# A change to a kernel

A Trainium2 kernel in Tile for eight cores. Each change is traced through the code before it is run; then its result is given, and at the end why.

## The inputs

From the reference program:

~~~python
D_MODEL = 1024
BATCH = 1
SEQ = 512
DEPTH = 1
PLE_DIM = 256
GRID_W = 64
ATTN_HEAD_DIM = 64
ATTN_HEADS = (D_MODEL // 2) // ATTN_HEAD_DIM
ATTN_KV_HEADS = ATTN_HEADS // 4
RET_HEAD_DIM = 128
RET_HEADS = (D_MODEL // 2) // RET_HEAD_DIM
ATTN_Q_W = ATTN_HEADS * ATTN_HEAD_DIM
ATTN_KV_W = ATTN_KV_HEADS * ATTN_HEAD_DIM
RET_W = RET_HEADS * RET_HEAD_DIM
IN_SPLITS = (ATTN_Q_W, ATTN_KV_W, ATTN_KV_W, RET_W, RET_W, RET_W, RET_W, D_MODEL, D_MODEL)
IN_W = ATTN_Q_W + 2 * ATTN_KV_W + 4 * RET_W + 2 * D_MODEL
D_FF = 4 * D_MODEL
Q_BLOCK = 128
RET_CHUNK = 128
ROPE_THETA = 10000.0
NORM_EPS = 1e-6
GN_EPS = 1e-5
kernel_name = "hybrid_gqa_retention_gated_encoder"
_drawn_inputs = setup_float32
def setup_float32(seed: int = 0) -> dict:
    key = jax.random.key(0)
    ks = jax.random.split(key, 20)
    f32 = jnp.float32
    def w(k, shape, fan_in):
        return jax.random.normal(k, shape, f32) * (fan_in ** -0.5)
    def gain(k, shape):
        return 1.0 + 0.05 * jax.random.normal(k, shape, f32)
    gamma0 = 1.0 - 2.0 ** (-5.0 - jnp.arange(RET_HEADS, dtype=f32))
    logit0 = jnp.log(gamma0) - jnp.log1p(-gamma0)
    decay_logit = logit0[None, None, :] + 0.05 * jax.random.normal(ks[5], (DEPTH, 2, RET_HEADS), f32)
    return {
        "x": jax.random.normal(ks[0], (BATCH, SEQ, D_MODEL), f32),
        "p": jax.random.normal(ks[1], (DEPTH, BATCH, SEQ, PLE_DIM), f32),
        "mix_norm": gain(ks[2], (DEPTH, D_MODEL)),
        "w_in": w(ks[3], (DEPTH, D_MODEL, IN_W), D_MODEL),
        "attn_q_norm": gain(ks[4], (DEPTH, ATTN_HEAD_DIM)),
        "attn_k_norm": gain(ks[6], (DEPTH, ATTN_HEAD_DIM)),
        "ret_decay_logit": decay_logit,
        "ret_norm_gain": gain(ks[7], (DEPTH, RET_W)),
        "w_attn_o": w(ks[8], (DEPTH, ATTN_Q_W, D_MODEL), ATTN_Q_W),
        "w_ret_o": w(ks[9], (DEPTH, RET_W, D_MODEL), RET_W),
        "w_out": w(ks[10], (DEPTH, D_MODEL, D_MODEL), D_MODEL),
        "mlp_norm": gain(ks[11], (DEPTH, D_MODEL)),
        "w_up": w(ks[12], (DEPTH, D_MODEL, D_FF), D_MODEL),
        "w_down": w(ks[13], (DEPTH, D_FF, D_MODEL), D_FF),
        "ple_norm": gain(ks[14], (DEPTH, D_MODEL)),
        "w_ple_gate": w(ks[15], (DEPTH, D_MODEL, D_MODEL), D_MODEL),
        "w_ple": w(ks[16], (DEPTH, PLE_DIM, D_MODEL), PLE_DIM),
        "final_norm": gain(ks[17], (D_MODEL,)),
    }
def setup_float32(seed=0):
    import zlib
    import numpy as np
    out = dict(_drawn_inputs(seed))
    spreads = {}
    factors = {'attn_q_norm': 8.0, 'attn_k_norm': 8.0, 'ret_norm_gain': 3.557, 'ple_norm': 27.29}
    for name, (base, spread) in spreads.items():
        noise = np.random.default_rng([zlib.crc32(name.encode()), seed]).standard_normal(out[name].shape)
        drawn = base * np.exp(spread * noise) if base else spread * noise
        out[name] = __import__('jax').numpy.asarray(drawn.astype(out[name].dtype))
    for name, factor in factors.items():
        out[name] = (out[name] * factor).astype(out[name].dtype)
    return out
def setup_inputs():
    return {k: jnp.asarray(v).astype(jnp.bfloat16) for k, v in setup_float32(0).items()}
~~~

## The kernel

This version passes the check below. Parts that the changes do not touch are left out, as marked.

~~~python
import ml_dtypes
import numpy as np
import concourse.bass as bass
from concourse import mybir
from concourse.kernels.custom_comms.operand import DstId, remote_transfer
from concourse.libnrt import PhysicalAddress, get_dma_mask_from_physical, logical_to_physical_core_id
G8 = [list(range(8))]
BF = mybir.dt.bfloat16
F32 = mybir.dt.float32
AF = mybir.ActivationFunctionType
ALU = mybir.AluOpType
AX = mybir.AxisListType
CORES = ("core_a", "core_b", "hbm")
def input_shard_spec():
    return {
        "p": (None, None, CORES, None),
        "w_up": (None, None, CORES),
        "w_down": (None, CORES, None),
    }
def _rope(head_dim):
    n = head_dim // 4
    freqs = (10000.0 ** (-np.arange(n, dtype=np.float32) / n)).astype(np.float32)
    row = np.repeat(np.arange(8, dtype=np.float32), 64)
    col = np.tile(np.arange(64, dtype=np.float32), 8)
    ang = np.concatenate([row[:, None] * freqs, col[:, None] * freqs], -1)
    return np.cos(ang).astype(np.float32), np.sin(ang).astype(np.float32)
def _tables():
    ca, sa = _rope(64)
    cr, sr = _rope(128)
    ta = np.stack([ca, sa], 1).reshape(4, 128, 2, 32).transpose(1, 0, 2, 3)
    tr = np.stack([cr, sr], 1)
    tk = np.zeros((2, 128, 4, 2, 64), np.float32)
    tk[0] = (tr * 128 ** -0.25).reshape(4, 128, 2, 64).transpose(1, 0, 2, 3)
    tk[1, :, :, 0] = 1.0
    off = np.zeros((2, 128, 1), np.float32)
    off[1] = 256.0
    bf = ml_dtypes.bfloat16
    return np.ascontiguousarray(ta.reshape(128, 256)), tk.reshape(256, 512).astype(bf), off.reshape(256, 1)
def kernel(tc, ins, outs):
    nc = tc.nc
    out = outs[0]
    ta_d, tk_d, off_d = [nc.inline_tensor(t, name=n) for t, n in zip(_tables(), ("tab_a", "tab_k", "tab_off"))]
    w_in = ins["w_in"]
    with tc.sbuf_pool(name="sb", bufs=1) as sb, tc.psum_pool(name="psp", bufs=8) as pp, \
            tc.manual_schedule(engines={mybir.EngineType.PE, mybir.EngineType.Activation, mybir.EngineType.DVE, mybir.EngineType.SP, mybir.EngineType.Pool}):
        SHARE = {"rl": "xn", "distl": "xn", "dn": "hT", "mA": "qa", "mB": "qb",
                 "sm": "CT", "x1p": "ST", "yf": "junk1", "sq3": "junk0", "esb": "dw", "gt": "dist", "outn": "thg", "gp": "gsl"}
        def T(shape, dt, name):
            return sb.tile(shape, dt, name=name, tag=SHARE.get(name, name))
        def PS(shape, dt, name):
            return pp.tile(shape, dt, name=name, tag="ps")
# ... lines 52 to 56 left out
        ZP = [(0, 1), (1, 1), (2, 2), (4, 2), (6, 2)]
        z_rx = [T([128, 8, n, 64], BF, f"z_rx{i}") for i, (_, n) in enumerate(ZP)]
        ZK = [(i, j) for i, (_, n) in enumerate(ZP) for j in range(n)]
        PIECES = [(0, 2), (2, 2), (4, 2), (6, 1), (7, 1)]
        m_rx = [T([128, 8, n, 64], BF, f"m_rx{i}") for i, (_, n) in enumerate(PIECES)]
        out_rx = T([128, 8, 512], BF, "out_rx")[:]
        shared = [t[:] for t in (kv_rx, qg_rx, *g_rxs, oT_rx, ry_rx, *z_rx, *m_rx)] + [out_rx]
        ones = T([128, 128], BF, "ones")
        nc.vector.memset(ones[:], 1.0)
        wz = T([128, 512], BF, "wz")
        nc.vector.memset(wz[:], 0.0)
# ... lines 68 to 70 left out
        nc.vector.memset(out_rx, 0.0)
        ident = T([128, 128], BF, "ident")
        nc.gpsimd.affine_select(out=ident[:], in_=ones[:], compare_op=ALU.is_equal, fill=0.0, base=0,
                                pattern=[[-1, 128]], channel_multiplier=1)
        xn = T([128, 4, 1024], BF, "xn")
        gn8 = T([8, 128], BF, "gn8")
        gn16 = T([16, 128], BF, "gn16")
        nc.sync.dma_start(out=gn8[0:8, :], in_=ins["mix_norm"][0, :].rearrange("(k p) -> k p", p=128))
        for t in range(4):
            (nc.sync if t == 1 else nc.scalar).dma_start(out=xn[:, t, :], in_=ins["x"][0, t * 128:(t + 1) * 128, :])
        nc.scalar.preload_act_table_set("natural_log_exp_and_others")
        ta = T([128, 4, 2, 32], F32, "ta")
# ... lines 83 to 88 left out
        nc.sync.dma_start(out=off[:], in_=off_d[bass.ds(hf * 128, 128), :])
        def wload(dst, col, n):
            nc.sync.dma_start(out=dst, in_=w_in[0, :, bass.ds(col, n)].rearrange("(k p) n -> p k n", p=128))
        wA = T([128, 8, 192], BF, "wA")
        wload(wA[:, :, 0:64], pid * 64, 64)
        wload(wA[:, :, 64:128], kvh * 64 + 512, 64)
        wload(wA[:, :, 128:192], kvh * 64 + 640, 64)
        nc.sync.dma_start(out=ta[:], in_=ta_d[:, :].rearrange("p (a b c) -> p a b c", a=4, b=2))
        nc.sync.dma_start(out=aqk[:, 0, :], in_=ins["attn_q_norm"][0, :].partition_broadcast(128))
        nc.sync.dma_start(out=aqk[:, 1, :], in_=ins["attn_k_norm"][0, :].partition_broadcast(128))
        dl = T([128, 2], BF, "dl")
        nc.sync.dma_start(out=dl[:], in_=ins["ret_decay_logit"][0, :, bass.ds(h, 1)].rearrange("a b -> (a b)").partition_broadcast(128))
        wR = T([128, 8, 128], BF, "wR")
        wload(wR[:], h * 128 + hf * 512 + 1280, 128)
# ... lines 103 to 105 left out
        wload(wQ[:], h * 128 + hf * 1536 + 768, 128)
        wG = T([128, 8, 256], BF, "wG")
        wload(wG[:], pid * 256 + 2816, 256)
        rgn = T([128, 128], BF, "rgn")
        nc.sync.dma_start(out=rgn[:], in_=ins["ret_norm_gain"][0, bass.ds(h * 128, 128)].partition_broadcast(128))
        xo = T([64, 1024], BF, "xo")
        nc.sync.dma_start(out=xo[:], in_=ins["x"][0, bass.ds(pid * 64, 64), :])
        wao = T([128, 4, 1024], BF, "wao")
        for j in range(4):
            nc.sync.dma_start(out=wao[:, j, :], in_=ins["w_attn_o"][0, :, :].rearrange("(r j p) n -> j r p n", r=8, j=4)[j])
        wro = T([128, 4, 1024], BF, "wro")
        wout = T([128, 8, 1024], BF, "wout")
        wup = T([128, 8, 512], BF, "wup")
        wdn = T([128, 4, 1024], BF, "wdn")
        wpg = T([128, 8, 1024], BF, "wpg")
        wpl = T([128, 2, 1024], BF, "wpl")
        pn = T([64, 256], BF, "pn")
        fgb = T([2, 512], BF, "fgb")
        def kload(dst, src, i, n, gate=None):
            if gate is not None:
                nc.vector.tensor_copy(out=dst[0:1, i, 0:1], in_=gate)
            nc.sync.dma_start(out=dst[:, i:i + n, :], in_=src[0, i * 128:(i + n) * 128, :].rearrange("(k p) n -> p k n", p=128))
        def load_wout(i, gate=None):
            g, hh = i // 2, i % 2
            dst = wout[:].rearrange("p (b k g) n -> p b g k n", b=2, g=2)[:, hh, g]
            if gate is not None:
                nc.vector.tensor_copy(out=dst[0:1, 0, 0:1], in_=gate)
            nc.sync.dma_start(out=dst, in_=ins["w_out"][0].rearrange("(b k g p) n -> b g p k n", b=2, g=2, p=128)[hh, g])
        nc.gpsimd.dma_start(out=fgb[:], in_=ins["final_norm"][:].rearrange("(c d) -> c d", c=2))
        for i, n in enumerate(("mlp_norm", "ple_norm")):
            nc.gpsimd.dma_start(out=gn16[i * 8:8 + i * 8, :], in_=ins[n][0, :].rearrange("(k p) -> k p", p=128))
        mhalf = T([128, 64], F32, "mhalf")
        nc.gpsimd.memset(mhalf[:], -0.5)
        def rsqrt_pool(dst, src, n, p=128):
            nc.gpsimd.tensor_tensor(out=dst, in0=src, in1=mhalf[0:p, 0:n], op=ALU.pow)
        def rsqrt_act(dst, src, scale):
            nc.scalar.activation(out=dst, in_=src, func=AF.Ln, scale=scale, bias=eps[:, 0:1])
            nc.scalar.activation(out=dst, in_=dst, func=AF.Exp, scale=-0.5)
        dist = T([128, 640], F32, "dist")
        nc.gpsimd.iota(dist[:], pattern=[[1, 640]], base=-384, channel_multiplier=-1, allow_small_or_imprecise_dtypes=True)
        vv = T([128, 4, 65], BF, "vv")
        nc.gpsimd.memset(vv[:, :, 64:65], 1.0)
        qkT = T([65, 2, 512], BF, "qkT")
        nc.gpsimd.memset(qkT[64:65, 1, :], 1.0)
        def warm(n):
            pw = PS([128, 512], F32, "warm_ps")
            for i in range(n):
                nc.tensor.matmul(pw[:], ones[:], wz[:], start=True, stop=True)
        warm(7)
        with tc.collective(replica_groups=G8, shared_outs=shared, sems=6 + 5 + len(PIECES) + 4) as cc:
            sems = list(cc.sems)
            def send(dst, src, **kw):
                s = sems.pop(0)
                inc = cc.remote_dma_broadcast_einops(dst, src, remote_sem=s, **kw)
                cc.wait_inc(s, inc, acquire=[dst])
            def p2p(acquire, inc, targets):
                sem = sems.pop(0)
                for arm in tc.SwitchCoreId([mybir.EngineType.Pool], n=512):
                    rank = arm.logical % 8
                    transfers = []
                    todo = targets(rank)
                    for i, (r, dst, src) in enumerate(todo):
                        to = logical_to_physical_core_id(arm.logical - rank + r, arm.node_id_4, trn_type="TRN2")
                        pa = PhysicalAddress.from_phys(to)
# ... lines 170 to 172 left out
                        mask = sum(1 << e for e in free[i * w:i * w + w])
                        transfers.append(remote_transfer(dst_ids=[DstId(rid=pa.rid, pnc=pa.pnc)], dma_engine_mask=mask, remote_sem=sem.sem, src=src, dst=dst))
                    cc.remote_dma_fused(transfers)
                cc.wait_inc(sem, inc, acquire=[acquire])
            QUARTER = [(slice(c * 64, c * 64 + 64), slice(e * 256, e * 256 + 256)) for e in range(2) for c in range(2)]
            def gather0(dst, src):
                four = [sems.pop(0) for _ in range(4)]
                for arm in tc.SwitchCoreId([mybir.EngineType.Pool], n=512):
# ... lines 181 to 185 left out
                    for i, sem in enumerate(four):
                        c2, ch = QUARTER[i]
                        cc.remote_dma(dst[c2, rank, ch], src[c2, ch], remote_sem=sem, pid=pa.pnc, routing_id=pa.rid, dma_engine_mask=mask)
                    if rank == 0:
                        for i, sem in enumerate(four):
                            c2, ch = QUARTER[i]
                            cc.wait_inc(sem, 64, acquire=[dst[c2, :, ch]])
            gf = T([128, 24], F32, "gf")
            gps = PS([128, 8], BF, "gps")
            nc.tensor.transpose(gps[:], gn8[0:8, :], ident[0:8, 0:8])
            nc.vector.tensor_copy(out=gf[:, 0:8], in_=gps[:])
            ss1 = T([128, 4], F32, "ss1")
# ... lines 198 to 200 left out
            def sq_act(t):
                nc.scalar.activation(out=junk[0][:], in_=xn[:, t, :], func=AF.Square, accum_out=ss1[:, t:t + 1])
            def sq_dve(t):
                nc.vector.scalar_tensor_tensor(out=junk[1][:], in0=xn[:, t, :], scalar=1.0, in1=xn[:, t, :], op0=ALU.mult,
                                               op1=ALU.mult, accum_out=ss1[:, t:t + 1])
            def rst(t):
                if t == 2:
                    nc.scalar.activation(out=rstd1[:, t:t + 1], in_=ss1[:, t:t + 1], func=AF.Ln, bias=eps[:, 1:2])
                    nc.scalar.activation(out=rstd1[:, t:t + 1], in_=rstd1[:, t:t + 1], func=AF.Exp, scale=-0.5)
                else:
                    nc.gpsimd.tensor_scalar(out=rstd1[:, t:t + 1], in0=ss1[:, t:t + 1], scalar1=1024e-6, scalar2=None, op0=ALU.add)
                    rsqrt_pool(rstd1[:, t:t + 1], rstd1[:, t:t + 1], 1)
            dgx = T([128, 4, 128], BF, "dgx")
            def scl(t):
                (nc.gpsimd if t < 2 else nc.vector).tensor_scalar(out=dgx[:, t], in0=ident[:], scalar1=rstd1[:, t:t + 1], scalar2=32.0, op0=ALU.mult, op1=ALU.mult)
            psX = {}
            def xT(t):
                for b in range(2):
                    ps = psX[t, b] = PS([128, 4, 128], F32, "xT_ps")
                    for k in range(4):
                        kt = b * 4 + k
                        nc.tensor.matmul(ps[:, k], xn[:, t, kt * 128:(kt + 1) * 128], dgx[:, t], start=True, stop=True)
            def xD(t):
                nc.vector.tensor_tensor(out=hT[:, 0:4, t * 128:(t + 1) * 128], in0=psX[t, 0][:], in1=gf[:, 0:4].unsqueeze(2).broadcast_to([128, 4, 128]), op=ALU.mult)
            def xA(t):
                for kt in range(4, 8):
                    nc.scalar.activation(out=hT[:, kt, t * 128:(t + 1) * 128], in_=psX[t, 1][:, kt - 4], func=AF.Copy, scale=gf[:, kt:kt + 1])
# ... lines 228 to 250 left out
            CT = T([128, 4, 2, 64], F32, "CT")
            ST = T([128, 4, 2, 64], F32, "ST")
            def tabA():
                b4 = lambda ap: ap.unsqueeze(1).broadcast_to([128, 4, 2, 32])
                g1, g2 = b4(aqk[:, :, 0:32]), b4(aqk[:, :, 32:64])
                tt = lambda i: ta[:, :, i, :].unsqueeze(2).broadcast_to([128, 4, 2, 32])
                nc.gpsimd.tensor_tensor(out=CT[:, :, :, 0:32], in0=tt(0), in1=g1, op=ALU.mult)
                nc.gpsimd.tensor_tensor(out=CT[:, :, :, 32:64], in0=tt(0), in1=g2, op=ALU.mult)
                nc.gpsimd.tensor_tensor(out=ST[:, :, :, 32:64], in0=tt(1), in1=g1, op=ALU.mult)
            def tabB():
                for i in range(2):
                    nc.vector.scalar_tensor_tensor(out=ST[:, :, i, 0:32], in0=ta[:, :, 1, :], scalar=-1.0, in1=aqk[:, i, 32:64].unsqueeze(1).broadcast_to([128, 4, 32]),
                                                   op0=ALU.mult, op1=ALU.mult)
# ... lines 264 to 271 left out
            def projA(t):
                if t % 2 == 0:
                    psA[t // 2] = PS([128, 2, 192], F32, "A_ps")
                for kt in range(8):
                    nc.tensor.matmul(psA[t // 2][:, t % 2], hT[:, kt, t * 128:(t + 1) * 128], wA[:, kt, :], start=(kt == 0), stop=(kt == 7))
            def qkA(hh):
                return psA[hh][:, :, 0:128].rearrange("p t (a d) -> p t a d", a=2)
            def statA(hh):
                nc.scalar.activation(out=sqj[:, hh * 2:hh * 2 + 2], in_=qkA(hh), func=AF.Square)
            def sumA(hh):
                s2 = slice(hh * 2, hh * 2 + 2)
                nc.vector.tensor_reduce(out=ssq[:, s2], in_=sqj[:, s2], axis=AX.X, op=ALU.add)
            def normA(hh):
                s2 = slice(hh * 2, hh * 2 + 2)
                rsqrt_act(rqk[:, s2], ssq[:, s2], 1.0 / 64)
                nc.vector.tensor_tensor(out=qn[:, s2], in0=qkA(hh), in1=rqk[:, s2].unsqueeze(3).broadcast_to([128, 2, 2, 64]), op=ALU.mult)
            def evacV(hh):
                nc.scalar.copy(out=vv[:, hh * 2:hh * 2 + 2, 0:64], in_=psA[hh][:, :, 128:192])
            def ropeA(hh):
                s2 = slice(hh * 2, hh * 2 + 2)
                nc.vector.tensor_tensor(out=qa[:, s2], in0=qn[:, s2], in1=CT[:, s2], op=ALU.mult)
                nc.vector.tensor_tensor(out=qb[:, s2, :, 0:32], in0=qn[:, s2, :, 32:64], in1=ST[:, s2, :, 0:32], op=ALU.mult)
                nc.vector.tensor_tensor(out=qb[:, s2, :, 32:64], in0=qn[:, s2, :, 0:32], in1=ST[:, s2, :, 32:64], op=ALU.mult)
                nc.vector.tensor_tensor(out=qr[:, s2], in0=qa[:, s2], in1=qb[:, s2], op=ALU.add)
            def transA(hh):
                pt = PS([64, 2, 256], BF, "qkT_ps")
                for t2 in range(2):
                    t = hh * 2 + t2
                    for a in range(2):
                        nc.tensor.transpose(pt[:, a, t2 * 128:(t2 + 1) * 128], qr[:, t, a, :], ident[:])
                nc.vector.tensor_copy(out=qkT[0:64, :, hh * 256:(hh + 1) * 256], in_=pt[:])
            rkf = T([128, 2, 4, 128], BF, "rkf")
            ka = T([128, 2, 128], BF, "ka")
            kb = T([128, 2, 128], BF, "kb")
            kx = T([128, 2, 4, 128], BF, "kx")
            def rope128(dst, a, b, src, tab, n, eng):
                half = lambda ap, i: ap[:, :, i * 64:(i + 1) * 64]
                c2 = tab[:, :, 0, :].unsqueeze(2).broadcast_to([128, n, 2, 64])
                eng.tensor_tensor(out=a.rearrange("p t (a d) -> p t a d", a=2), in0=src.rearrange("p t (a d) -> p t a d", a=2), in1=c2, op=ALU.mult)
                eng.tensor_tensor(out=half(b, 0), in0=half(src, 1), in1=tab[:, :, 1, :], op=ALU.mult)
                eng.tensor_tensor(out=half(b, 1), in0=half(src, 0), in1=tab[:, :, 1, :], op=ALU.mult)
                eng.tensor_tensor(out=half(dst, 0), in0=half(a, 0), in1=half(b, 0), op=ALU.subtract)
                eng.tensor_tensor(out=half(dst, 1), in0=half(a, 1), in1=half(b, 1), op=ALU.add)
            psK = {}
            def projK(a, t):
                if t % 2 == 0:
                    psK[a, t // 2] = PS([128, 2, 128], F32, "K_ps")
                w = (wR, wQ)[a]
                for kt in range(8):
                    nc.tensor.matmul(psK[a, t // 2][:, t % 2], hT[:, kt, t * 128:(t + 1) * 128], w[:, kt, :], start=(kt == 0), stop=(kt == 7))
            def evacK(a, hh):
                s2 = slice(hh * 2, hh * 2 + 2)
                nc.scalar.copy(out=rkf[:, a, s2], in_=psK[a, hh][:])
            kap = T([128, 2, 128], BF, "kap")
            kbp = T([128, 2, 128], BF, "kbp")
            def ropeK(a, hh, pool=False):
                s2 = slice(hh * 2, hh * 2 + 2)
                if pool:
                    rope128(kx[:, a, s2], kap[:], kbp[:], rkf[:, a, s2], tkb[:, s2], 2, nc.gpsimd)
                else:
                    rope128(kx[:, a, s2], ka[:], kb[:], rkf[:, a, s2], tkb[:, s2], 2, nc.vector)
            def shareK():
                p2p(kv_rx[:], 16, lambda rank: [(r, kv_rx[:, rank % 2], kx[:, 0]) for r in (rank, rank ^ 1)])
            def shareQ():
                p2p(qg_rx[:], 16, lambda rank: [(r, qg_rx[:, rank % 2], kx[:, 1, r % 2 * 2:r % 2 * 2 + 2]) for r in (rank, rank ^ 1)])
            kT = T([128, 512], BF, "kT")
            def transK():
                pk = [PS([128, 256], BF, "rkT_ps") for _ in range(2)]
                for jt in range(4):
                    nc.tensor.transpose(pk[jt // 2][:, jt % 2 * 128:(jt % 2 + 1) * 128], kv_rx[:, 0, jt], ident[:])
                nc.vector.tensor_copy(out=kT[:, 0:256], in_=pk[0][:])
                nc.scalar.copy(out=kT[:, 256:512], in_=pk[1][:])
            negm = T([128, 4], BF, "negm")
            PT = T([128, 4, 512], BF, "PT")
            psS = {}
            def scoreS(t):
                psS[t] = PS([128, 512], F32, "S_ps")
                nc.tensor.matmul(psS[t][:], qkT[0:64, 0, t * 128:(t + 1) * 128], qkT[0:64, 1, :], start=True, stop=True)
            def maxS(t):
                nc.vector.tensor_reduce(out=negm[:, t:t + 1], in_=psS[t][:], axis=AX.X, op=ALU.max, negate=True)
            def rowmax(hh):
                psm = PS([1, 256], F32, "m_ps")
                for t2 in range(2):
                    t = hh * 2 + t2
                    nc.tensor.matmul(psm[:, t2 * 128:(t2 + 1) * 128], negm[:, t:t + 1], ident[:], start=True, stop=True)
                nc.scalar.copy(out=qkT[64:65, 0, hh * 256:hh * 256 + 256], in_=psm[:])
            def scoreT(hh):
                cols = slice(hh * 256, hh * 256 + 256)
                for k2 in range(2):
                    ps = PS([128, 2, 256], F32, "ST_ps")
                    for k1 in range(2):
                        kt = k2 * 2 + k1
                        nc.tensor.matmul(ps[:, k1, :], qkT[:, 1, kt * 128:(kt + 1) * 128], qkT[:, 0, cols], start=True, stop=True)
                    nc.scalar.activation(out=PT[:, k2 * 2:k2 * 2 + 2, cols], in_=ps[:], func=AF.Exp, scale=0.125)
            rec = T([128, 4], F32, "rec")
            on = T([128, 4, 64], BF, "on")
            def pv(hh):
                pso = PS([128, 2, 65], F32, "o_ps")
                for t2 in range(2):
                    t = hh * 2 + t2
                    for kt in range(4):
                        nc.tensor.matmul(pso[:, t2, :], PT[:, kt, t * 128:(t + 1) * 128], vv[:, kt, :], start=(kt == 0), stop=(kt == 3))
                s2 = slice(hh * 2, hh * 2 + 2)
                nc.vector.reciprocal(out=rec[:, s2], in_=pso[:, :, 64])
                for t2 in range(2):
                    t = hh * 2 + t2
                    nc.scalar.activation(out=on[:, t, :], in_=pso[:, t2, 0:64], func=AF.Copy, scale=rec[:, t:t + 1])
            oT = T([64, 512], BF, "oT")
            def transO():
                pst = PS([64, 512], BF, "oT_ps")
                for t in range(4):
                    nc.tensor.transpose(pst[:, t * 128:(t + 1) * 128], on[:, t, :], ident[:])
                nc.scalar.copy(out=oT[:], in_=pst[:])
                send(oT_rx[:], oT[:], rearrange="R (j p) (S f) -> S (R p) j f", sizes={"j": 4, "p": 16})
            da = T([128, 2], F32, "da")
# ... lines 387 to 391 left out
            def decay_m():
                nc.gpsimd.tensor_scalar(out=cst[:, 0:1], in0=off[:], scalar1=-1.0, scalar2=None, op0=ALU.mult)
                nc.gpsimd.tensor_scalar(out=dm[:], in0=dist[:], scalar1=cst[:, 0:1], scalar2=None, op0=ALU.min)
            def decay1():
                nc.gpsimd.tensor_tensor(out=dw[:], in0=dm[:], in1=cst[:, 1:2].broadcast_to([128, 640]), op=ALU.mult)
            def decay_a():
                nc.scalar.activation(out=da[:], in_=dl[:], func=AF.Abs)
                nc.scalar.activation(out=da[:], in_=da[:], func=AF.Exp, scale=-1.0)
                nc.scalar.activation(out=da[:], in_=da[:], func=AF.Ln, bias=1.0)
            def decay():
                nc.vector.scalar_tensor_tensor(out=lg[:], in0=dl[:], scalar=0.0, in1=da[:], op0=ALU.min, op1=ALU.subtract)
                nc.vector.scalar_tensor_tensor(out=cst[:, 1:2], in0=lg[:, 0:1], scalar=-1.0, in1=lg[:, 1:2], op0=ALU.mult, op1=ALU.subtract)
                nc.vector.tensor_tensor(out=cst[:, 2:3], in0=cst[:, 0:1], in1=lg[:, 1:2], op=ALU.mult)
            rgnh = T([128, 128], F32, "rgnh")
            distl = T([128, 640], F32, "distl")
            def distlf():
                nc.scalar.activation(out=distl[:], in_=dist[:], func=AF.Copy, scale=lg[:, 0:1])
            def decay2():
                nc.gpsimd.tensor_tensor(out=dw[:], in0=distl[:], in1=dw[:], op=ALU.add)
            def decay_exp():
                nc.scalar.activation(out=Dm[:], in_=dw[:], func=AF.Exp, bias=cst[:, 2:3])
            rqT = T([128, 256], BF, "rqT")
            def transQ():
                pq = PS([128, 256], BF, "rqT_ps")
                for it in range(2):
                    nc.tensor.transpose(pq[:, it * 128:(it + 1) * 128], qg_rx[:, 0, it], ident[:])
                nc.vector.tensor_copy(out=rqT[:], in_=pq[:])
            RS = T([128, 4, 256], BF, "RS")
            def scoreR(j2):
                ps = PS([128, 2, 256], F32, "R_ps")
                for j in range(2):
                    jt = j2 * 2 + j
                    nc.tensor.matmul(ps[:, j, :], kT[:, jt * 128:(jt + 1) * 128], rqT[:], start=True, stop=True)
                for j in range(2):
                    jt = j2 * 2 + j
                    nc.vector.tensor_tensor(out=RS[:, jt, :], in0=ps[:, j, :], in1=Dm[:, 384 - jt * 128:640 - jt * 128], op=ALU.mult)
            bst = T([128, 2, 6], F32, "bst")
            mv = T([128, 2, 2], F32, "mv")
            vr = T([128, 2], F32, "vr")
            grs = T([128, 2], F32, "grs")
            thg = T([128, 2, 128], F32, "thg")
            gsl = T([128, 2, 128], F32, "gsl")
            ryn = T([128, 2, 128], BF, "ryn")
            ryT = T([128, 256], BF, "ryT")
            rgh = T([128, 2, 128], F32, "rgh")
            def silu_a():
                nc.gpsimd.tensor_tensor(out=rgh[:], in0=qg_rx[:, 1], in1=rgnh[:].unsqueeze(1).broadcast_to([128, 2, 128]), op=ALU.mult)
            def silu_b():
                nc.scalar.activation(out=thg[:], in_=qg_rx[:, 1], func=AF.Tanh, scale=0.5)
            def silu_c():
                nc.gpsimd.tensor_tensor(out=gsl[:], in0=thg[:], in1=rgh[:], op=ALU.mult)
                nc.gpsimd.tensor_tensor(out=gsl[:], in0=gsl[:], in1=rgh[:], op=ALU.add)
            psY = []
            def retY():
                psy = PS([128, 2, 128], F32, "y_ps")
                psY.append(psy)
                for it in range(2):
                    for jt in range(4):
                        nc.tensor.matmul(psy[:, it, :], RS[:, jt, it * 128:(it + 1) * 128], kv_rx[:, 1, jt], start=(jt == 0), stop=(jt == 3))
            def retS():
                psy = psY[0]
                for it in range(2):
                    nc.vector.bn_stats(out=bst[:, it, :], in_=psy[:, it, :])
                for it in range(2):
                    nc.vector.bn_aggr(out=mv[:, it, :], in_=bst[:, it, :])
                nc.vector.tensor_scalar(out=vr[:], in0=mv[:, :, 1], scalar1=1e-5, scalar2=None, op0=ALU.add)
                rsqrt_pool(grs[:], vr[:], 2)
            dgy = T([128, 2, 128], BF, "dgy")
            def retN():
                psy = psY[0]
                for it in range(2):
                    nc.vector.scalar_tensor_tensor(out=ryn[:, it, :], in0=psy[:, it, :], scalar=mv[:, it, 0:1], in1=gsl[:, it, :],
                                                   op0=ALU.subtract, op1=ALU.mult)
            def retD():
                for it in range(2):
                    nc.vector.tensor_scalar(out=dgy[:, it, :], in0=ident[:], scalar1=grs[:, it:it + 1], scalar2=None, op0=ALU.mult)
            def transY():
                psyt = PS([128, 256], F32, "yT_ps")
                for it in range(2):
                    nc.tensor.matmul(psyt[:, it * 128:(it + 1) * 128], ryn[:, it, :], dgy[:, it, :], start=True, stop=True)
                nc.vector.tensor_copy(out=ryT[:], in_=psyt[:])
                p2p(ry_rx[:], 12, lambda rank: [(rank % 2 * 4 + s, ry_rx[:, rank // 2], ryT[:, s * 64:s * 64 + 64]) for s in range(4)])
            tg = T([128, 2, 512], BF, "tg")
            ev = lambda ap, g: ap.rearrange("p (a b) f -> p a b f", b=2)[:, :, g, :]
            psG = [None, None]
            def sendG(g):
                send(g_rxs[g][:], tg[:, g, :], rearrange="R p (S f) -> S p R f")
            def projG(g, k0, k1):
                if k0 == 0:
                    psG[g] = PS([128, 512], F32, "G_ps")
                ps = psG[g]
                for kt in range(k0, k1):
                    nc.tensor.matmul(ps[:], wG[:, kt, g * 128:(g + 1) * 128], hT[:, kt, :], start=(kt == 0), stop=(kt == 7))
            def gateT(g):
                nc.scalar.activation(out=tg[:, g, :], in_=psG[g][:], func=AF.Tanh, scale=0.5)
                sendG(g)
            def gps2():
                gp = PS([128, 16], BF, "gps2")
                nc.tensor.transpose(gp[:], gn16[:], ident[0:16, 0:16])
                nc.vector.tensor_copy(out=gf[:, 8:24], in_=gp[:])
            tabA()
# ... lines 493 to 496 left out
            xD(3)
            projA(1)
            decay_a()
            tabB()
            decay()
            decay1()
            projA(2)
            statA(0)
            sumA(0)
            projA(3)
            statA(1)
            normA(0)
            sumA(1)
            ropeA(0)
            for t in range(4):
                projK(0, t)
            evacK(0, 0)
            normA(1)
            evacK(0, 1)
            nc.scalar.preload_act_table_set("exp_and_others")
            ropeK(0, 0, pool=True)
            ropeK(0, 1, pool=True)
            projK(1, 0)
            projK(1, 1)
            ropeA(1)
            gps2()
            transA(0)
            projK(1, 2)
            projK(1, 3)
            shareK()
            kload(wro, ins["w_ret_o"], 0, 1, kx[0:1, 0, 3, 0:1])
            evacK(1, 0)
            evacK(1, 1)
            evacV(0)
            evacV(1)
            distlf()
            transA(1)
            ropeK(1, 0)
            ropeK(1, 1)
            shareQ()
            decay2()
            kload(wro, ins["w_ret_o"], 1, 1, kx[0:1, 1, 3, 0:1])
            kload(wro, ins["w_ret_o"], 2, 2)
            for i in range(2):
                load_wout(i)
            nc.gpsimd.tensor_scalar(out=rgnh[:], in0=rgn[:], scalar1=0.5, scalar2=None, op0=ALU.mult)
            projG(0, 0, 4)
            scoreS(0)
            scoreS(1)
            scoreS(2)
            scoreS(3)
            maxS(0)
            maxS(1)
            projG(0, 4, 8)
            transK()
            maxS(2)
            rowmax(0)
            scoreT(0)
            maxS(3)
            decay_exp()
            transQ()
            silu_a()
            scoreR(0)
            scoreR(1)
            rowmax(1)
            scoreT(1)
            silu_b()
            silu_c()
            projG(1, 0, 4)
            retY()
            retS()
            gateT(0)
            pv(0)
            pv(1)
            projG(1, 4, 8)
            retN()
            retD()
            transY()
            gateT(1)
            transO()
            ident2 = T([128, 128], BF, "ident2")
            nc.gpsimd.tensor_scalar(out=ident2[:], in0=ident[:], scalar1=2.0, scalar2=None, op0=ALU.mult)
            half = T([2, 128], BF, "half")
            nc.gpsimd.affine_select(out=half[:], in_=ones[0:2, :], compare_op=ALU.is_ge, fill=0.0, base=0, pattern=[[1, 128]], channel_multiplier=-64)
            nc.gpsimd.affine_select(out=half[:], in_=half[:], compare_op=ALU.is_ge, fill=0.0, base=63, pattern=[[-1, 128]], channel_multiplier=64)
            pair = T([128, 128], F32, "pair")
            for a in range(2):
                nc.gpsimd.tensor_copy(out=pair[:, a * 64:a * 64 + 64], in_=ident[:, 0:64])
                nc.gpsimd.tensor_tensor(out=pair[:, a * 64:a * 64 + 64], in0=pair[:, a * 64:a * 64 + 64], in1=ident[:, 64:128], op=ALU.add)
            load_wout(2, ryT[0:1, 0:1])
            load_wout(3)
            kload(wup, ins["w_up"], 0, 4)
            pxo = PS([128, 8, 64], BF, "xoT_ps")
            for kt in range(8):
                nc.tensor.transpose(pxo[:, kt, :], xo[:, kt * 128:(kt + 1) * 128], ident[0:64, 0:64])
            warm(3)
            xoT = T([128, 8, 64], BF, "xoT")
            nc.scalar.copy(out=xoT[:], in_=pxo[:])
            mg = T([128, 8, 64], BF, "mg")
            mA = T([128, 8, 64], BF, "mA")
            mB = T([128, 2, 4, 64], BF, "mB")
            pr = [PS([128, 4, 64], F32, f"Br_ps{i}") for i in range(2)]
            pa = [PS([128, 4, 64], F32, f"Ba_ps{i}") for i in range(2)]
            kload(wpl, ins["w_ple"], 0, 1)
            nc.sync.dma_start(out=pn[:], in_=ins["p"][0, 0, :, :])
            warm(1)
            for g in range(2):
                for m4 in range(4):
                    m = m4 * 2 + g
                    for kt in range(4):
                        nc.tensor.matmul(pr[g][:, m4, :], wro[:, kt, m * 128:(m + 1) * 128],
                                         ry_rx[:, kt, :], start=(kt == 0), stop=(kt == 3))
                for m4 in range(4):
                    m = m4 * 2 + g
                    for kt in range(4):
                        nc.tensor.matmul(pa[g][:, m4, :], wao[:, kt, m * 128:(m + 1) * 128], oT_rx[:, kt, :], start=(kt == 0), stop=(kt == 3))
                nc.vector.scalar_tensor_tensor(out=mB[:, g], in0=g_rxs[g][:, 4:8], scalar=1.0, in1=pr[g][:], op0=ALU.add, op1=ALU.mult)
                nc.vector.scalar_tensor_tensor(out=ev(mA[:], g), in0=g_rxs[g][:, 0:4], scalar=1.0, in1=pa[g][:], op0=ALU.add, op1=ALU.mult)
                nc.vector.tensor_tensor(out=ev(mg[:], g), in0=ev(mA[:], g), in1=mB[:, g], op=ALU.add)
            gh = T([128, 8], F32, "gh")
            nc.vector.tensor_scalar(out=gh[:], in0=gf[:, 8:16], scalar1=0.5, scalar2=None, op0=ALU.mult)
            pc = [PS([128, 2, 64], F32, f"C_ps{i}") for i in range(4)]
            z = T([128, 8, 64], BF, "z")
            x1 = T([128, 8, 64], F32, "x1")
            sq1 = T([128, 8, 64], BF, "sq1")
            for m in range(8):
                nc.tensor.matmul(pc[m // 2][:, m % 2, :], ident2[:], xoT[:, m, :], start=(m % 2 == 0), stop=False)
            for k4 in range(2):
                for m in range(8):
                    for kt in range(k4, 8, 2):
                        nc.tensor.matmul(pc[m // 2][:, m % 2, :], wout[:, kt, m * 128:(m + 1) * 128], mg[:, kt, :], start=False, stop=(kt == 7 and m % 2 == 1))
                    if k4 == 1 and m % 2 == 1:
                        i = m // 2
                        nc.vector.tensor_tensor(out=z[:, m - 1:m + 1, :], in0=pc[i][:], in1=gh[:, m - 1:m + 1].unsqueeze(2).broadcast_to([128, 2, 64]), op=ALU.mult)
                        for j, (m0, n) in enumerate(ZP):
                            if m0 in (m - 1, m):
                                send(z_rx[j][:], z[:, m0:m0 + n], repeat="R p k f -> S p R k f")
            for i in range(4):
                sl = slice(i * 2, i * 2 + 2)
                nc.scalar.activation(out=sq1[:, sl], in_=pc[i][:], func=AF.Square, scale=0.5)
                nc.scalar.mul(out=x1[:, sl], in_=pc[i][:], mul=0.5)
            kload(wup, ins["w_up"], 4, 4, z[0:1, 7, 0:1])
            for i in range(2):
                kload(wdn, ins["w_down"], i * 2, 2)
            for i in range(4):
                kload(wpg, ins["w_ple_gate"], i * 2, 2, z[0:1, 7, 0:1])
            kload(wpl, ins["w_ple"], 1, 1, z[0:1, 7, 0:1])
            r1sq = T([128, 64], F32, "r1sq")
            def stat1():
                ps1 = PS([128, 64], F32, "ss1_ps")
                for kt in range(8):
                    nc.tensor.matmul(ps1[:], ones[:], sq1[:, kt, :], start=(kt == 0), stop=(kt == 7))
                nc.vector.tensor_scalar(out=r1sq[:], in0=ps1[:], scalar1=1.0 / 1024, scalar2=1e-6, op0=ALU.mult, op1=ALU.add)
                nc.vector.reciprocal(out=r1sq[:], in_=r1sq[:])
            pu = [PS([128, 512], F32, f"u_ps{d}") for d in range(4)]
            uT = T([128, 4, 512], BF, "uT")
            rl = T([128, 4, 512], F32, "rl")
            def up(k2, d):
                for kt in k2:
                    i, j = ZK[kt]
                    nc.tensor.matmul(pu[d][:].rearrange("p (r f) -> p r f", r=8), wup[:, kt, d * 128:(d + 1) * 128], z_rx[i][:, :, j, :],
                                     start=(kt == 0), stop=(kt == 7))
            def relu2(d):
                nc.scalar.activation(out=rl[:, d, :], in_=pu[d][:], func=AF.Relu)
                nc.vector.tensor_tensor(out=uT[:, d, :], in0=rl[:, d, :], in1=rl[:, d, :], op=ALU.mult)
# ... lines 662 to 672 left out
            def scaleG(kt):
                nc.vector.tensor_scalar(out=wpg[:, kt, :], in0=wpg[:, kt, :], scalar1=gf[:, 16 + kt:17 + kt], scalar2=None, op0=ALU.mult)
            z2 = T([128, 8, 64], BF, "z2")
            sq2 = T([128, 8, 64], BF, "sq2")
            sm = T([128, 8, 64], F32, "sm")
            x1p = T([128, 8, 64], F32, "x1p")
            dn = T([128, 8, 512], BF, "dn")
            psD = [None] * 8
            def down(m, ds):
                if psD[m] is None:
                    psD[m] = PS([128, 512], F32, "d_ps")
                ps = psD[m]
                for d in ds:
                    nc.tensor.matmul(ps[:], wdn[:, d, m * 128:(m + 1) * 128], uT[:, d, :], start=(d == 0), stop=(d == 3))
                if ds[-1] == 3:
                    nc.scalar.copy(out=dn[:, m, :], in_=ps[:])
            def sendD(i):
                m0, n = PIECES[i]
                send(m_rx[i][:], dn[:, m0:m0 + n, :], rearrange="R p m (S f) -> S p R m f")
            pe_ = PS([128, 8, 64], F32, "E_ps")
            ps2 = PS([64, 1], F32, "ss2_ps")
            def reduce(i):
# ... lines 695 to 697 left out
                if i < 3:
                    nc.vector.tensor_reduce(out=sm[:, sl], in_=m_rx[i][:].rearrange("p r m f -> p m f r"), axis=AX.X, op=ALU.add)
                    nc.vector.tensor_tensor(out=sm[:, sl], in0=sm[:, sl], in1=r1b, op=ALU.mult)
                else:
                    ps = PS([128, n, 64], F32, "rs_ps")
                    for r in range(8):
                        nc.tensor.matmul(ps[:], ident[:], m_rx[i][:, r], start=(r == 0), stop=(r == 7))
                    nc.vector.tensor_tensor(out=sm[:, sl], in0=ps[:], in1=r1b, op=ALU.mult)
                nc.vector.tensor_tensor(out=z2[:, sl], in0=sm[:, sl], in1=x1[:, sl], op=ALU.add)
            def reduceA(i):
                m0, n = PIECES[i]
                sl = slice(m0, m0 + n)
                nc.scalar.activation(out=sq2[:, sl], in_=z2[:, sl], func=AF.Square)
            def gateE(i):
                m0, n = PIECES[i]
                for kt in range(m0, m0 + n):
                    for m in range(8):
                        nc.tensor.matmul(pe_[:, m, :], wpg[:, kt, m * 128:(m + 1) * 128], z2[:, kt, :], start=(kt == 0 and m == 0), stop=(kt == 7 and m == 7))
            def sumE(i):
                m0, n = PIECES[i]
                for kt in range(m0, m0 + n):
                    nc.tensor.matmul(ps2[:], sq2[:, kt, :], ones[:, 0:1], start=(kt == 0), stop=(kt == 7))
            pleh = T([128, 8, 64], BF, "pleh")
            fg32 = T([128, 512], BF, "fg32")
            def fgain():
                psf = PS([128, 512], F32, "fg_ps")
                nc.tensor.matmul(psf[:], half[:], fgb[:], start=True, stop=True)
                nc.scalar.mul(out=fg32[:], in_=psf[:], mul=32.0)
            def ple():
                ppt = PS([128, 2, 64], BF, "pT_ps")
                for kt in range(2):
                    nc.tensor.transpose(ppt[:, kt, :], pn[:, kt * 128:(kt + 1) * 128], ident[0:64, 0:64])
                pT = T([128, 2, 64], BF, "pT")
                nc.scalar.copy(out=pT[:], in_=ppt[:])
                return pT
            def ple2(pT):
                ppl = PS([128, 8, 64], F32, "ple_ps")
                for m in range(8):
                    for kt in range(2):
                        nc.tensor.matmul(ppl[:, m, :], wpl[:, kt, m * 128:(m + 1) * 128], pT[:, kt, :], start=(kt == 0), stop=(kt == 1))
                nc.scalar.mul(out=pleh[:], in_=ppl[:], mul=0.5)
            def addP():
                nc.gpsimd.tensor_tensor(out=x1p[:], in0=x1[:], in1=pleh[:], op=ALU.add)
            ALL = (0, 1, 2, 3)
# ... lines 742 to 836 left out
~~~

## The check

Each version is built for the chip and then run in the instruction-level simulator with its race detector on. The run must end, and the outputs must be finite and agree with the reference within bounds. A version can fail by a data race, a semaphore race, a deadlock, NaN or inf, wrong values, a read of memory that it has not written, or a refusal by the build. The simulator fills memory that was never written with NaN and refuses most reads of bytes that still belong to an earlier tile. Tile gives a tile its slot at its first write; tiles of one tag take their slots in the order in which the code first writes them, while other ready work may be reordered; a deadlock over slots is found when the kernel is built.

## Change 1, to the kernel above

~~~diff
--- before.py
+++ after.py
@@ -121,9 +121,9 @@
         wpl = T([128, 2, 1024], BF, "wpl")
         pn = T([64, 256], BF, "pn")
         fgb = T([2, 512], BF, "fgb")
-        def kload(dst, src, i, n, gate=None):
+        def kload(dst, src, i, n, gate=None, eng=nc.vector):
             if gate is not None:
-                nc.vector.tensor_copy(out=dst[0:1, i, 0:1], in_=gate)
+                eng.tensor_copy(out=dst[0:1, i, 0:1], in_=gate)
             nc.sync.dma_start(out=dst[:, i:i + n, :], in_=src[0, i * 128:(i + n) * 128, :].rearrange("(k p) n -> p k n", p=128))
         def load_wout(i, gate=None):
             g, hh = i // 2, i % 2
@@ -147,6 +147,8 @@
         nc.gpsimd.memset(vv[:, :, 64:65], 1.0)
         qkT = T([65, 2, 512], BF, "qkT")
         nc.gpsimd.memset(qkT[64:65, 1, :], 1.0)
+        ident2 = T([128, 128], BF, "ident2")
+        nc.gpsimd.tensor_scalar(out=ident2[:], in0=ident[:], scalar1=2.0, scalar2=None, op0=ALU.mult)
         def warm(n):
             pw = PS([128, 512], F32, "warm_ps")
             for i in range(n):
@@ -299,7 +301,10 @@
                     t = hh * 2 + t2
                     for a in range(2):
                         nc.tensor.transpose(pt[:, a, t2 * 128:(t2 + 1) * 128], qr[:, t, a, :], ident[:])
-                nc.vector.tensor_copy(out=qkT[0:64, :, hh * 256:(hh + 1) * 256], in_=pt[:])
+                if hh == 0:
+                    nc.vector.tensor_copy(out=qkT[0:64, :, hh * 256:(hh + 1) * 256], in_=pt[:])
+                else:
+                    nc.scalar.copy(out=qkT[0:64, :, hh * 256:(hh + 1) * 256], in_=pt[:])
             rkf = T([128, 2, 4, 128], BF, "rkf")
             ka = T([128, 2, 128], BF, "ka")
             kb = T([128, 2, 128], BF, "kb")
@@ -339,7 +344,7 @@
                 pk = [PS([128, 256], BF, "rkT_ps") for _ in range(2)]
                 for jt in range(4):
                     nc.tensor.transpose(pk[jt // 2][:, jt % 2 * 128:(jt % 2 + 1) * 128], kv_rx[:, 0, jt], ident[:])
-                nc.vector.tensor_copy(out=kT[:, 0:256], in_=pk[0][:])
+                nc.scalar.copy(out=kT[:, 0:256], in_=pk[0][:])
                 nc.scalar.copy(out=kT[:, 256:512], in_=pk[1][:])
             negm = T([128, 4], BF, "negm")
             PT = T([128, 4, 512], BF, "PT")
@@ -415,7 +420,7 @@
                 pq = PS([128, 256], BF, "rqT_ps")
                 for it in range(2):
                     nc.tensor.transpose(pq[:, it * 128:(it + 1) * 128], qg_rx[:, 0, it], ident[:])
-                nc.vector.tensor_copy(out=rqT[:], in_=pq[:])
+                nc.scalar.copy(out=rqT[:], in_=pq[:])
             RS = T([128, 4, 256], BF, "RS")
             def scoreR(j2):
                 ps = PS([128, 2, 256], F32, "R_ps")
@@ -512,32 +517,32 @@
                 projK(0, t)
             evacK(0, 0)
             normA(1)
+            distlf()
             evacK(0, 1)
             nc.scalar.preload_act_table_set("exp_and_others")
             ropeK(0, 0, pool=True)
-            ropeK(0, 1, pool=True)
+            decay2()
             projK(1, 0)
             projK(1, 1)
             ropeA(1)
-            gps2()
-            transA(0)
             projK(1, 2)
             projK(1, 3)
+            transA(0)
+            kload(wro, ins["w_ret_o"], 0, 2)
+            ropeK(0, 1)
             shareK()
-            kload(wro, ins["w_ret_o"], 0, 1, kx[0:1, 0, 3, 0:1])
             evacK(1, 0)
             evacK(1, 1)
-            evacV(0)
-            evacV(1)
-            distlf()
             transA(1)
             ropeK(1, 0)
             ropeK(1, 1)
+            kload(wro, ins["w_ret_o"], 2, 1, kx[0:1, 0, 3, 0:1], nc.gpsimd)
             shareQ()
-            decay2()
-            kload(wro, ins["w_ret_o"], 1, 1, kx[0:1, 1, 3, 0:1])
-            kload(wro, ins["w_ret_o"], 2, 2)
-            for i in range(2):
+            evacV(0)
+            evacV(1)
+            decay_exp()
+            kload(wro, ins["w_ret_o"], 3, 1, kx[0:1, 1, 3, 0:1], nc.gpsimd)
+            for i in range(3):
                 load_wout(i)
             nc.gpsimd.tensor_scalar(out=rgnh[:], in0=rgn[:], scalar1=0.5, scalar2=None, op0=ALU.mult)
             projG(0, 0, 4)
@@ -547,21 +552,20 @@
             scoreS(3)
             maxS(0)
             maxS(1)
+            transK()
             projG(0, 4, 8)
-            transK()
             maxS(2)
+            maxS(3)
             rowmax(0)
             scoreT(0)
-            maxS(3)
-            decay_exp()
             transQ()
             silu_a()
+            silu_b()
+            silu_c()
             scoreR(0)
             scoreR(1)
             rowmax(1)
             scoreT(1)
-            silu_b()
-            silu_c()
             projG(1, 0, 4)
             retY()
             retS()
@@ -572,19 +576,9 @@
             retN()
             retD()
             transY()
+            transO()
             gateT(1)
-            transO()
-            ident2 = T([128, 128], BF, "ident2")
-            nc.gpsimd.tensor_scalar(out=ident2[:], in0=ident[:], scalar1=2.0, scalar2=None, op0=ALU.mult)
-            half = T([2, 128], BF, "half")
-            nc.gpsimd.affine_select(out=half[:], in_=ones[0:2, :], compare_op=ALU.is_ge, fill=0.0, base=0, pattern=[[1, 128]], channel_multiplier=-64)
-            nc.gpsimd.affine_select(out=half[:], in_=half[:], compare_op=ALU.is_ge, fill=0.0, base=63, pattern=[[-1, 128]], channel_multiplier=64)
-            pair = T([128, 128], F32, "pair")
-            for a in range(2):
-                nc.gpsimd.tensor_copy(out=pair[:, a * 64:a * 64 + 64], in_=ident[:, 0:64])
-                nc.gpsimd.tensor_tensor(out=pair[:, a * 64:a * 64 + 64], in0=pair[:, a * 64:a * 64 + 64], in1=ident[:, 64:128], op=ALU.add)
-            load_wout(2, ryT[0:1, 0:1])
-            load_wout(3)
+            load_wout(3, ryT[0:1, 0:1])
             kload(wup, ins["w_up"], 0, 4)
             pxo = PS([128, 8, 64], BF, "xoT_ps")
             for kt in range(8):
@@ -635,6 +629,13 @@
                 sl = slice(i * 2, i * 2 + 2)
                 nc.scalar.activation(out=sq1[:, sl], in_=pc[i][:], func=AF.Square, scale=0.5)
                 nc.scalar.mul(out=x1[:, sl], in_=pc[i][:], mul=0.5)
+            half = T([2, 128], BF, "half")
+            nc.gpsimd.affine_select(out=half[:], in_=ones[0:2, :], compare_op=ALU.is_ge, fill=0.0, base=0, pattern=[[1, 128]], channel_multiplier=-64)
+            nc.gpsimd.affine_select(out=half[:], in_=half[:], compare_op=ALU.is_ge, fill=0.0, base=63, pattern=[[-1, 128]], channel_multiplier=64)
+            pair = T([128, 128], F32, "pair")
+            for a in range(2):
+                nc.gpsimd.tensor_copy(out=pair[:, a * 64:a * 64 + 64], in_=ident[:, 0:64])
+                nc.gpsimd.tensor_tensor(out=pair[:, a * 64:a * 64 + 64], in0=pair[:, a * 64:a * 64 + 64], in1=ident[:, 64:128], op=ALU.add)
             kload(wup, ins["w_up"], 4, 4, z[0:1, 7, 0:1])
             for i in range(2):
                 kload(wdn, ins["w_down"], i * 2, 2)
~~~

### Trace

1. The diff, hunk by hunk.
 - `kload` gains `eng=nc.vector`, which picks the engine of the gate copy into `dst[0:1, i, 0:1]`.
 - `ident2` (SBUF, bf16 [128,128]) moves up to just before `warm`. It is a Pool operation on `ident`.
 - `transA(1)`, the first copy of `transK`, and `transQ` are evacuated on `nc.scalar` instead of `nc.vector`. They write `qkT`, `kT` and `rqT`.
 - In the call list, `distlf` and `decay2` move up (`distl` has tag `xn`; `dw`). `ropeK(0, 1)` goes from Pool to DVE (`ka`, `kb`). `transA(0)` goes after `projK(1, 3)`. The call `gps2()` is removed. `evacV` goes after `shareQ`. `decay_exp` moves up. The `wro` and `wout` loads are regrouped.
 - `transK` goes before `projG(0, 4, 8)`. `maxS(3)` goes before `rowmax(0)`. `silu_b` and `silu_c` go before `scoreR`.
 - `transO` goes before `gateT(1)`. `half` and `pair` are removed there, and `load_wout(3)` now carries the gate.
 - `half` and `pair` reappear after the `sq1`/`x1` loop.

2. `kload` with `eng=nc.gpsimd`: the gates are `kx[0:1, 0, 3, 0:1]` and `kx[0:1, 1, 3, 0:1]`, and the targets are `wro[0:1, 2, 0:1]` and `wro[0:1, 3, 0:1]`. All are bf16 in SBUF. The Trainium skill's GPSIMD page bars PSUM, and no PSUM operand appears. Are all four `wro` blocks loaded? `(0, 2)` gives 0 and 1, `(2, 1)` gives 2, `(3, 1)` gives 3. For `wout`, `range(3)` gives 0, 1, 2 and the later call gives 3. Coverage is complete, and each gate copy precedes its own DMA in the code.

3. `ident2`: it reads `ident`, written by the earlier `affine_select`, and is read by `nc.tensor.matmul(pc[...], ident2[:], ...)` much later. The name is still bound there. Nothing is left open.

4. The evacuations on ScalarE. The inputs are PSUM tiles in bf16; the outputs are SBUF bf16. The PSUM page allows ScalarE reads of any dtype at element alignment. `transA(1)` writes `qkT[0:64, :, 256:512]`; the row 64 writers (`rowmax`, the memset) touch other partitions. Does the ACT order close a cycle? The run is `evacK(1,0)`, `evacK(1,1)`, the `transA(1)` copy, `evacV(0)`, `evacV(1)`, `decay_exp`. The `transA(1)` copy waits for PE, which waits for `ropeA(1)` on DVE, which needs `normA(1)`, already issued on ACT. No wait points to a later ACT instruction.

5. `distlf` early. `distl` shares the slot of `xn`, whose last printed reads are the statistics and `xT`. These feed `hT` through `xD` and `xA`, which the projections consume. `distl` is first written after `normA(1)`, which depends on `projA(2)` and `projA(3)`. `lg` comes from `decay()`, called earlier. `decay2` on Pool reads `distl` and the `dw` of `decay1()`, also earlier. `decay_exp` then waits on Pool's `decay2`, which stands after `ropeK(0, 0, pool=True)`, whose only awaited input is `evacK(0, 0)`, earlier on ACT. The chain runs forward.

6. `ropeK(0, 1)` on DVE. It uses `ka` and `kb`, also used by the later `ropeK(1, 0)` and `ropeK(1, 1)` on the same engine; Tile records those reuse dependencies. The input `rkf[:, 0, 2:4]` is written by `evacK(0, 1)`, earlier. `shareK()` reads `kx[:, 0]` after both halves, one from Pool and one from DVE, in code order. The body of `p2p` is partly left out; the printed source operand is unchanged.

7. PSUM slots, eight under tag `ps`. With `evacV` late, the live set around `transA(1)` is at most `psA[0]`, `psA[1]`, `psK[0,0]`, `psK[0,1]`, `psK[1,0]`, `psK[1,1]`, and two `qkT_ps`: eight. The next first write is `G_ps` at `projG(0, 0, 4)`, and it needs one release. `psK[0,0]` and `psK[0,1]` are released by `evacK(0, *)`, early on ACT; `psA` is released by `evacV`, which reads finished projections. PE can proceed.

8. The score phase. After `G_ps`, four `S_ps` and two `rkT_ps` are taken, seven in all if none is freed. `m_ps` is the eighth. `scoreT(0)` then needs releases. `maxS(0..3)` on DVE free the four `S_ps`, now all before `rowmax(0)`; both `rkT_ps` are freed by ACT copies that precede the `rowmax(0)` copy. `G_ps` stays until `gateT(0)`, later, but it is only one slot. `transK` now waits for `kv_rx` in PE order before `projG(0, 4, 8)`; the remote send does not depend on that projection.

9. `silu_b` and `silu_c` early. `thg` needs `qg_rx[:, 1]`, covered by `shareQ`; `gsl` needs `rgh` from `silu_a`, just above. `rgnh` is written by Pool before. `gsl` is read in `retN`, after. `transO` before `gateT(1)` swaps which of `sems` each `send` pops. Every core runs the same list, so the pairing agrees; each `send` waits on the semaphore it popped.

10. `half` and `pair` later. Printed lines between the old and new places use neither, and `fgain`, which reads `half`, is defined after the new place. Each name is written before a printed read.

11. The removed `gps2()`. What did it write? Its body is `nc.tensor.transpose(gp[:], gn16[:], ident[0:16, 0:16])` and `nc.vector.tensor_copy(out=gf[:, 8:24], in_=gp[:])`. `gf` is [128, 24] F32, and the only other printed writer is `nc.vector.tensor_copy(out=gf[:, 0:8], in_=gps[:])`. Does an added line restore the call? The added lines in that hunk are `distlf()`, `decay2()`, `transA(0)`, two-argument and gated `kload` calls, `ropeK(0, 1)`, `evacV`, `decay_exp` and the `range(3)` loop. No hunk adds `gps2()`. The definition remains; no printed call does. Lines 493 to 496 and 742 to 836 are left out and not altered; the printed call was the transpose's one visible use.

12. The readers of columns 8 to 23. `nc.vector.tensor_scalar(out=gh[:], in0=gf[:, 8:16], scalar1=0.5, ...)` is unconditional. `scaleG(kt)` reads `gf[:, 16 + kt:17 + kt]`; its call is not printed. For `gh`, all eight columns come from bytes without a writer. The tag `gf` is not in `SHARE`, so no earlier tile filled this slot with finite values; it holds the simulator's NaN. Then `z` is `pc[i] * gh`, NaN in every one of its 8 × 64 columns, and it is sent to all cores through `z_rx`, into `up`.

13. Weighing. The copies, slots, queues and semaphores close on printed lines. The fault that is certain on every schedule is the `gh` read of `gf[:, 8:16]`, which has lost its only printed writer. It is met first at that `tensor_scalar`, before any output exists. It would be seen as a read of unwritten memory, or, if the simulator reports only its contents, as NaN in `gh` and `z`. The forecast is a failure at that read, with NaN the close second description.

Verdict before the run: it reads memory that it has not written, or goes out of bounds (chance of passing: 4 in 100).

### Result

The version read memory that it had not written, or went out of bounds.

~~~text
concourse.bass_interp.WorkerFailure: Worker process crashed during simulation: 2 (exit code 1), 3 (exit code 1), 4 (exit code 1), 5 (exit code 1), 6 (exit code 1), 7 (exit code 1), 8 (exit code 1)
Worker 2 raised RuntimeError: Attempt to read data for sbuf tensor gf_202 (id: 55) accessed memory that's uninitialized
(The other workers' errors are in this exception's `raised`, and on stderr.)
~~~

## Trying a fix

Steps 11 and 12 found it: worker 2's message names `gf_202` (id 55), the tile whose columns 8 to 23 lost their writer with `gps2()`. The call must precede `gh`; after `gateT(1)` its PSUM slot is needed only once the score phase is over.

~~~diff
--- before.py
+++ after.py
@@ -579,4 +579,5 @@
             transO()
             gateT(1)
+            gps2()
             load_wout(3, ryT[0:1, 0:1])
             kload(wup, ins["w_up"], 0, 4)
~~~

The transpose of `gn16` and the copy into `gf[:, 8:24]` again precede `gh` and the definition of `scaleG`. The added `gps2` tile takes one `ps` slot, before `pxo`, and DVE frees it without waiting on later PE work. `gn16` and `ident` are long written. The remaining risk is a second fault in the moved score phase, in the early `distl` or in left-out lines, which the read of `gf` may have hidden; it looks small. Chance of passing: 90 in 100.

The patched version passed the check.

The run confirms that one `gps2()` call ahead of `load_wout(3, ryT[0:1, 0:1])` suffices under the check; it was not run on a chip. The patch cures the fault and keeps every line of the change except the missing call. It gives up little: the transpose now stands before those of `pxo`, and its DVE copy before the gate copy of `load_wout(3)`. The old place, after `ropeA(1)`, is another candidate, not tried.

## Why change 1 failed

The deciding rule, that a read of unwritten memory is refused, is the check's. In the first kernel the call between `ropeA(1)` and `transA(0)` supplied the columns to both printed readers, `gh` and `scaleG`. A chip would be harmed as well: by the code, `z` would be scaled by leftover bytes instead of the `mlp_norm` gains (not run).

The trace in hindsight. The cause was the real one. Step 11 decided it, by showing that no hunk adds the call back, and step 12 followed 8 of the 16 lost columns to `gh` and the other 8 to `scaleG`.

Three side statements are false. Step 5 says of `ropeK(0, 0, pool=True)` "whose only awaited input is `evacK(0, 0)`"; the same call also reads `tkb[:, s2]`. Step 9 says "each `send` waits on the semaphore it popped"; `cc.wait_inc` here only declares the count, and later accesses on that core to the `acquire` buffer wait. Step 11 lists "two-argument" `kload` calls; the added ungated call, `kload(wro, ins["w_ret_o"], 0, 2)`, has four arguments.

Step 11 rested on the left-out lines holding no second call ahead of the read, which the result supports. The result also settles the doubt of step 13: the read itself was refused, before any NaN was reported. Step 6 left `p2p` open; the patched version passed with `shareK` and `shareQ` as the change placed them, so the read of `gf` hid no fault of theirs that the check finds.

To carry over. When a change reorders a long list of calls, match every removed call with an added one; for one that does not return, find what only it wrote and who still reads it.
